# A change to a kernel

A Trainium2 kernel in Tile. Each change is traced through the code before it is run; then its result is given, and at the end why.

## The inputs

From the reference program:

~~~python
D_MODEL = 1024
BATCH = 1
SEQ = 512
DEPTH = 2
DEC_BATCH = 8
DEC_SEQ = 16
PAST_LEN = 128
CHUNK = 64
N_META = 16
D_MIX = D_MODEL
DQK = 64
DVA = 2 * DQK
W_A = D_MIX // 2
H_A = W_A // DVA
C_CONV = D_MIX // 4
CONV_W = 31
DK_C = 64
DV_C = 64
H_C = (D_MIX // 4) // DV_C
D_FF = 2816
FFN_CONV_W = 3
N_BUCKETS = 32
MAX_DIST = 128
Q_BLOCK = 128
REC_BLOCK = 16
EPS = 1e-6
NEG = -1e30
IN_SIZES = (H_A * 2 * DQK, H_A * 2 * DQK, W_A, 2 * C_CONV, H_C * DK_C, H_C * DV_C, H_C * DK_C, H_C * DV_C)
IN_COLS = sum(IN_SIZES)
kernel_name = "hymba_diffattn_conformer_hgrn2_stream"
_drawn_inputs = setup_inputs
def setup_inputs(seed: int = 0) -> dict:
    key = jax.random.key(seed)
    ks = jax.random.split(key, 40)
    def nrm(k, shape, s):
        return jax.random.normal(k, shape, jnp.float32) * s
    return {
        'x_prompt': nrm(ks[0], (BATCH, SEQ, D_MODEL), 1.0),
        'x_sample': nrm(ks[1], (DEC_BATCH, DEC_SEQ, D_MODEL), 1.0),
        'cache_k': nrm(ks[2], (DEPTH, DEC_BATCH, PAST_LEN, H_A, 2, DQK), 1.0),
        'cache_v': nrm(ks[3], (DEPTH, DEC_BATCH, PAST_LEN, H_A, DVA), 1.0),
        'state_conv': nrm(ks[4], (DEPTH, DEC_BATCH, CONV_W - 1, C_CONV), 0.5),
        'state_hgrn': nrm(ks[5], (DEPTH, DEC_BATCH, H_C, DK_C, DV_C), 0.3),
        'state_ffn': nrm(ks[6], (DEPTH, DEC_BATCH, FFN_CONV_W - 1, D_FF), 0.7),
        'meta_tokens': nrm(ks[7], (N_META, D_MODEL), 1.0),
        'rel_bias': nrm(ks[8], (N_BUCKETS, H_A), 0.5),
        'g_mix': 1.0 + nrm(ks[9], (DEPTH, D_MODEL), 0.02),
        'w_in': nrm(ks[10], (DEPTH, D_MODEL, IN_COLS), D_MODEL ** -0.5),
        'g_q': 1.0 + nrm(ks[11], (DEPTH, DQK), 0.02),
        'g_k': 1.0 + nrm(ks[12], (DEPTH, DQK), 0.02),
        'lam_q1': nrm(ks[13], (DEPTH, DQK), 0.1),
        'lam_k1': nrm(ks[14], (DEPTH, DQK), 0.1),
        'lam_q2': nrm(ks[15], (DEPTH, DQK), 0.1),
        'lam_k2': nrm(ks[16], (DEPTH, DQK), 0.1),
        'g_diff': 1.0 + nrm(ks[17], (DEPTH, W_A), 0.02),
        'conv_w': nrm(ks[18], (DEPTH, CONV_W, C_CONV), CONV_W ** -0.5),
        'conv_b': nrm(ks[19], (DEPTH, C_CONV), 0.02),
        'ln_g': 1.0 + nrm(ks[20], (DEPTH, C_CONV), 0.02),
        'ln_b': nrm(ks[21], (DEPTH, C_CONV), 0.02),
        'lb_logits': nrm(ks[22], (DEPTH, H_C * DK_C), 0.5),
        'g_hgrn': 1.0 + nrm(ks[23], (DEPTH, H_C * DV_C), 0.02),
        'w_out': nrm(ks[24], (DEPTH, D_MIX, D_MODEL), D_MIX ** -0.5),
        'g_ffn': 1.0 + nrm(ks[25], (DEPTH, D_MODEL), 0.02),
        'w_up': nrm(ks[26], (DEPTH, D_MODEL, 2 * D_FF), D_MODEL ** -0.5),
        'ffn_conv_w': nrm(ks[27], (DEPTH, FFN_CONV_W, D_FF), FFN_CONV_W ** -0.5),
        'ffn_conv_b': nrm(ks[28], (DEPTH, D_FF), 0.02),
        'w_down': nrm(ks[29], (DEPTH, D_FF, D_MODEL), D_FF ** -0.5),
        'g_final': 1.0 + nrm(ks[30], (D_MODEL,), 0.02),
    }
def setup_inputs(seed=0):
    import zlib
    import numpy as np
    out = dict(_drawn_inputs(seed))
    spreads = {}
    factors = {'g_q': 3.919,
     'g_k': 2.912,
     'g_diff': 4.077,
     'conv_b': 3.295,
     'ln_g': 6.049,
     'ln_b': 6.304,
     'g_hgrn': 7.573,
     'ffn_conv_b': 4.15,
     'g_final': 2.77}
    for name, (base, spread) in spreads.items():
        noise = np.random.default_rng([zlib.crc32(name.encode()), seed]).standard_normal(out[name].shape)
        drawn = base * np.exp(spread * noise) if base else spread * noise
        out[name] = __import__('jax').numpy.asarray(drawn.astype(out[name].dtype))
    for name, factor in factors.items():
        out[name] = (out[name] * factor).astype(out[name].dtype)
    return out
~~~

## The kernel

This version passes the check below. Parts that the changes do not touch are left out, as marked.

~~~python
import math
from contextlib import ExitStack
import numpy as np
import concourse.bass as bass
import concourse.tile as tile
from concourse import mybir
from concourse._compat import with_exitstack
F32 = mybir.dt.float32
F32R = mybir.dt.float32r
I32 = mybir.dt.int32
AF = mybir.ActivationFunctionType
ALU = mybir.AluOpType
AX = mybir.AxisListType
D = 1024
NM = 16
TP = 528
NS = 8
SL = 16
T = 656
HC = 328
PAST = 128
DFF = 2816
NFF = 22
CW = 31
EPS = 1e-6
NEG = -1e30
LS = 656
NSLOT = 53
NPOOL = 8
TPS = 2
NU = 3
FE = 2
FE2 = 2
NR = 3
QES = (0, 0)
NPG = 2
FFN = "V1 G2 V2 S0 G3 D0 V3 G4 V4 G5 V5 S1 G6 D1 V6 G7 V7 G8 V8 G9 V9 S2 G10 V10 S3 D2"
FR = 12
BK = 24
ORDER = "k0 q0 v0 z0 i0 c0 b0 a0 b1 a1 k1 q1 v1 z1 i1 c1 k2 q2 v2 g0 g1 k3 q3 v3"
NW = 4
PARTS = ((0, 6), (6, 6), (12, 6), (18, 4))
CA, CB, CC = ((0, 328), (328, 656)), ((12, 334), (334, 656)), ((16, 336), (336, 656))
NE = 7
LEVELS = (1, 2, 4, 8, 16, 32, 64)
KORD = [4, 5, 6, 7, 0, 1, 2, 3]
COLS, NCOL = {}, 0
for _n, _w in (("id", 128), ("b64", 128), ("g_mix", 16), ("g_ffn", 16), ("g_fin", 8), ("g_hgrn", 4), ("ln_g", 4),
               ("g_q", 2), ("g_k", 2), ("g_diff", 8), ("ln_b", 4), ("conv_b", 4), ("lb", 4), ("ffn_b", 44), ("cvw", 124),
               ("fcw", 132), ("mk", 6 * 64), ("sm", 8), ("sel", 96), ("own", 24), ("cm", 2)):
    COLS[_n] = (NCOL, _w)
    NCOL += _w
NGAIN = 52
def constants():
# ... lines 55 to 68 left out
    n = np.arange(24)
    cst["own"] = (3 * (n // 8) + s3[:, None] == n % 8) & (s3[:, None] < 3)
    cst["cm"] = np.stack([c == 0, c == 1], axis=1)
    rel = np.arange(LS) - 527
# ... lines 73 to 78 left out
def pack(x):
    x = {k: np.asarray(v) for k, v in x.items()}
    cst, onehot = constants()
    def ch(a):
        return a.reshape(-1, 128).T
    small = dict(cst)
    for nm, src in (("g_mix", "g_mix"), ("g_ffn", "g_ffn"), ("g_fin", "g_final"), ("g_hgrn", "g_hgrn"), ("ln_g", "ln_g"),
                    ("g_diff", "g_diff"), ("ln_b", "ln_b"), ("conv_b", "conv_b"), ("lb", "lb_logits"),
                    ("ffn_b", "ffn_conv_b"), ("cvw", "conv_w"), ("fcw", "ffn_conv_w")):
        small[nm] = ch(x[src])
    small["g_q"] = np.concatenate([x["g_q"].T, x["g_q"].T])
    small["g_k"] = np.concatenate([x["g_k"].T, x["g_k"].T])
# ... lines 91 to 99 left out
    def blk(w, order=None):
        l, k, n = w.shape
        w = w.reshape(l, k // 128, 128, n // 128, 128)
        if order is not None:
            w = w[:, order]
        return w.transpose(0, 3, 2, 1, 4).reshape(l, n // 128, 128, k)
# ... lines 106 to 110 left out
OUTS = [("y", (8, 128, T - NM)), ("k", (2, 4, 128, T)), ("v", (2, 4, 128, T)), ("conv", (2, 2, 128, 270)),
        ("hgrn_p", (2, 2, 128, 64)), ("hgrn_s", (2, 2, 128, NS * 64)), ("ffn", (2, 128, NFF * 18))]
def unpack(r):
    y = r["y"].reshape(D, T - NM).T
    k = r["k"].transpose(0, 3, 1, 2).reshape(2, T, 4, 2, 64)
    v = r["v"].transpose(0, 3, 1, 2)
    conv = r["conv"].reshape(2, 256, 9, 30).transpose(0, 2, 3, 1)
    hp = r["hgrn_p"].reshape(2, 1, 4, 64, 64)
    hs = r["hgrn_s"].reshape(2, 4, 64, NS, 64).transpose(0, 3, 1, 2, 4)
    ffn = r["ffn"].reshape(2, 128, NFF, 9, 2).transpose(0, 3, 4, 2, 1).reshape(2, 9, 2, DFF)
    out = (y[:TP - NM].reshape(1, 512, D), y[TP - NM:].reshape(NS, SL, D),
           k[:, :TP].reshape(2, 1, TP, 4, 2, 64), v[:, :TP].reshape(2, 1, TP, 4, 128), conv[:, :1], hp, ffn[:, :1],
           k[:, TP:].reshape(2, NS, SL, 4, 2, 64), v[:, TP:].reshape(2, NS, SL, 4, 128), conv[:, 1:], hs, ffn[:, 1:])
    return tuple(np.ascontiguousarray(a) for a in out)
def dims(ap, *d, off=0):
    return bass.AP(ap.tensor, ap.offset + off, [list(ap.ap[0])] + [list(x) for x in d])
@with_exitstack
def trunk_kernel(ctx: ExitStack, tc: tile.TileContext, i: dict, o: dict, depth: int = 2):
    nc = tc.nc
    ctx.enter_context(nc.allow_non_contiguous_dma(reason="head and state slices"))
    const = ctx.enter_context(tc.tile_pool(name="const", bufs=1))
    wraw = ctx.enter_context(tc.tile_pool(name="wraw", bufs=NR))
    wsp = ctx.enter_context(tc.tile_pool(name="wsp", bufs=NW))
    wcb = ctx.enter_context(tc.tile_pool(name="wcb", bufs=NU))
    slots = ctx.enter_context(tc.tile_pool(name="slots", bufs=NSLOT))
    evs = ctx.enter_context(tc.tile_pool(name="evs", bufs=NE))
    small = ctx.enter_context(tc.tile_pool(name="small", bufs=8))
    psd = ctx.enter_context(tc.tile_pool(name="psd", bufs=3, space=bass.MemoryType.PSUM))
    psb = ctx.enter_context(tc.tile_pool(name="psb", bufs=5, space=bass.MemoryType.PSUM))
    V, A, G, PE = nc.vector, nc.scalar, nc.gpsimd, nc.tensor
    def S(name, dt=F32):
        return slots.tile([128, T], dt, tag="S", name=name)
    def SE(name):
        return evs.tile([128, 674], F32, tag="E", name=name)
    def PB(name):
        return psb.tile([128, 512], F32, tag="b", name=name)
    def PD(name):
        return psd.tile([128, 512], F32, tag="d", name=name)
    QE = [(A.copy, V.tensor_copy, G.tensor_copy)[n] for n in QES]
    HV = [slice(0, HC), slice(HC, T)]
    cst = const.tile([128, NCOL], F32, name="cst")
    xs = [S(f"x{m}") for m in range(8)]
    xdr = tc.dram_tile([8, 128, T], F32, name="x_scr")
    def sm_(name):
        c, w = COLS[name]
        return cst[:, c:c + w]
    ident, b64 = sm_("id"), sm_("b64")
    def mask(n):
        c = COLS["mk"][0] + (n - 1) * 64
        return cst[:, c:c + 64]
    onesd = const.tile([128, 3, 128], F32, name="onesd")
    for n, val in enumerate((1.0 / D, 1.0 / 128, 1.0 / 256)):
        G.memset(onesd[:, n], val)
    epsb = const.tile([128, 1], F32, name="epsb")
    G.memset(epsb, EPS)
    warm = const.tile([128, 1], F32, name="warm")
    A.activation(out=warm, in_=epsb, func=AF.Square)
    g0 = COLS["g_mix"][0]
    gs = cst[:, g0:g0 + NGAIN]
    nc.sync.dma_start(out=gs, in_=i["cst"][:, g0:g0 + NGAIN])
    V.tensor_scalar(out=gs, in0=gs, scalar1=-0.5, scalar2=None, op0=ALU.mult)
    def par(name, k):
        c = COLS[name][0] + k
        return cst[:, c:c + 1]
    cvw = sm_("cvw")
    fcw = sm_("fcw").rearrange("p (l n) -> p l n", l=2)
    neglam = const.tile([128, 2], F32, name="neglam")
    cvec = const.tile([128, 2], F32, name="cvec")
    lb = const.tile([128, 2, 2], F32, name="lb")
    omlb = const.tile([128, 2, 2], F32, name="omlb")
    gdl = const.tile([128, 8], F32, name="gdl")
    BS8 = const.tile([96, 4, 144], F32, name="BS8")
    scr = tc.dram_tile([4, 128, LS], F32, name="bias_scr")
    def setup():
# ... lines 185 to 192 left out
        lsum = const.tile([128, 2, 2], F32, name="lsum")
        V.tensor_reduce(out=lsum, in_=lprod, op=ALU.add, axis=AX.X)
        lexp = const.tile([128, 2, 2], F32, name="lexp")
        A.activation(out=lexp, in_=lsum, func=AF.Exp)
        V.tensor_tensor(out=neglam, in0=lexp[:, 1], in1=lexp[:, 0], op=ALU.subtract)
        for l in range(2):
            V.tensor_scalar(out=neglam[:, l:l + 1], in0=neglam[:, l:l + 1],
# ... lines 200 to 203 left out
        lbe = const.tile([128, 2, 2], F32, name="lbe")
        lbt = const.tile([128, 2], F32, name="lbt")
        lbl = sm_("lb").rearrange("p (l t) -> p l t", l=2)
        V.tensor_tensor(out=lbt, in0=lbl[:, 0], in1=lbl[:, 1], op=ALU.max)
        for l in range(2):
            V.tensor_tensor(out=lbe[:, l], in0=lbl[:, l], in1=lbt, op=ALU.subtract)
        A.activation(out=lbe, in_=lbe, func=AF.Exp)
        V.tensor_tensor(out=lbt, in0=lbe[:, 0], in1=lbe[:, 1], op=ALU.add)
        V.reciprocal(out=lbt, in_=lbt)
        V.memset(lb[:, 0], 0.0)
        V.tensor_tensor(out=lb[:, 1], in0=lbe[:, 1], in1=lbt, op=ALU.mult)
        V.tensor_scalar(out=omlb, in0=lb, scalar1=-1.0, scalar2=1.0, op0=ALU.mult, op1=ALU.add)
        for l in range(2):
            V.tensor_scalar(out=gdl[:, 4 * l:4 * l + 4], in0=sm_("g_diff")[:, 4 * l:4 * l + 4],
                            scalar1=-0.5 * (1.0 - (0.8 - 0.6 * math.exp(-0.3 * l))), scalar2=None, op0=ALU.mult)
        relb = const.tile([32, 4], F32, name="relb")
        nc.sync.dma_start(out=relb, in_=i["rel_bias"])
        oh = S("oh")
        nc.sync.dma_start(out=oh[:32, :LS], in_=i["onehot"])
        rb = S("rb")
        V.tensor_scalar(out=rb[:32, :4], in0=relb, scalar1=8.0, scalar2=None, op0=ALU.mult)
        fs = S("fs")
        for c in range(2):
            ps = PB(f"bps{c}")
            PE.matmul(ps[:4, :HC], lhsT=rb[:32, :4], rhs=oh[:32, HV[c]], start=True, stop=True)
            A.copy(fs[:4, HV[c]], ps[:4, :HC])
        nc.sync.dma_start(out=scr, in_=dims(fs[:4], (0, 128), (1, LS)))
        for s3 in range(3):
            for c in range(2):
                r0 = 32 * s3 + 16 * c
                nc.sync.dma_start(out=BS8[r0:r0 + 16],
                                  in_=bass.AP(scr.tensor, scr.offset + 399, [[LS - 1, 16], [128 * LS, 4], [1, 144]]))
    qx = [const.tile([128, 9, 2, 16], F32, name=f"qx{n}") for n in range(2)]
    for t in qx:
        G.memset(t, 0.0)
    GPW = 2 + TP + NS * 18
    def norm_r(ones, srcs, nm, cc=CA):
        r = S(f"r_{nm}")
        t = S(f"rt_{nm}")
        for c, (a, b) in enumerate(cc):
            ps = PB(f"np_{nm}{c}")
            n = b - a
            for j, s in enumerate(srcs):
                PE.matmul(ps[:, :n], lhsT=ones, rhs=s[:, a:b], start=j == 0, stop=j == len(srcs) - 1)
            A.activation(out=r[:, a:b], in_=ps[:, :n], func=AF.Abs_reciprocal_sqrt, bias=epsb, scale=1.0)
            A.activation(out=t[:, a:b], in_=r[:, a:b], func=AF.Square)
            V.scalar_tensor_tensor(out=t[:, a:b], in0=ps[:, :n], scalar=EPS, in1=t[:, a:b], op0=ALU.add, op1=ALU.mult)
        a, b = cc[0][0], cc[-1][1]
        V.scalar_tensor_tensor(out=r[:, a:b], in0=t[:, a:b], scalar=-3.0, in1=r[:, a:b], op0=ALU.add, op1=ALU.mult)
        return r
    def split(src, g, nm, a=0):
        hi = S(f"hi_{nm}", F32R)
        lo = S(f"lo_{nm}", F32R)
        if g is None:
            A.copy(hi[:, a:T], src[:, a:T])
            V.tensor_tensor(out=lo[:, a:T], in0=src[:, a:T], in1=hi[:, a:T].bitcast(F32), op=ALU.subtract)
        else:
            A.activation(out=hi[:, a:T], in_=src[:, a:T], func=AF.Identity, scale=g)
            V.scalar_tensor_tensor(out=lo[:, a:T], in0=src[:, a:T], scalar=g, in1=hi[:, a:T].bitcast(F32), op0=ALU.mult,
                                   op1=ALU.subtract)
        return hi, lo
    def w_load(w, k0, kt, parts=None):
        raw = wraw.tile([128, 8, 128], F32, tag="raw", name="raw")
        for a, b in parts or ((0, kt),):
            nc.sync.dma_start(out=raw[:, a:b], in_=w[:, (k0 + a) * 128:(k0 + b) * 128].rearrange("p (k n) -> p k n", n=128))
        return raw
    def w_split(raw, kt, a=0):
        half = 4 if kt in (4, 8) else 3
        units = []
        while a < kt:
            n = min(half, kt - a)
            hi = wsp.tile([128, 4, 128], F32R, tag="whi", name="whi")
            lo = wsp.tile([128, 4, 128], F32R, tag="wlo", name="wlo")
            A.copy(hi[:, :n], raw[:, a:a + n])
            V.tensor_tensor(out=lo[:, :n], in0=raw[:, a:a + n], in1=hi[:, :n].bitcast(F32), op=ALU.subtract)
            units += [(hi, lo, m) for m in range(n)]
            a += n
        return units
    def weights(w, k0, kt):
        return w_split(w_load(w, k0, kt), kt)
    def mm3(ps, unit, rr, ab, first, last):
        whi, wlo, n = unit
        hi, lo = rr
        a, b = ab
        for j, (ww, r) in enumerate(((whi, hi), (whi, lo), (wlo, hi))):
            PE.matmul(ps[:, :b - a], lhsT=ww[:, n], rhs=r[:, a:b], start=first and j == 0, stop=last and j == 2)
    def gemm1(units, ks, rhs, nm, ab, P=PD):
        ps = P(f"d_{nm}")
        for k in range(len(ks)):
            mm3(ps, units[k], rhs[ks[k]], ab, k == 0, k == len(ks) - 1)
        return ps
    def gemm(units, ks, rhs, nm, cc=CA, P=PD):
        return [gemm1(units, ks, rhs, f"{c}_{nm}", cc[c], P) for c in range(2)]
    def gemm_group(unit_lists, ks, rhs, nm, cc=CA):
        ps = [[PD(f"e0_{nm}"), PD(f"e1_{nm}")], [PD(f"e2_{nm}"), PB(f"e3_{nm}")], [PB(f"e4_{nm}"), PB(f"e5_{nm}")]]
        last = len(ks) - 1
        for k in range(len(ks)):
            for m, units in enumerate(unit_lists):
                for c in range(2):
                    mm3(ps[m][c], units[k], rhs[ks[k]], cc[c], k == 0, k == last)
        return ps
    def evict_r(ps, r, nm):
        t = SE(nm)
        for c, (a, b) in enumerate(CA):
            V.tensor_tensor(out=t[:, a:b], in0=ps[c][:, :b - a], in1=r[:, a:b], op=ALU.mult)
        return t
    sq_acc = {}
    def sq_add(m, ab=(0, T)):
        a, b = ab
        sq = S(f"sq{m}")
        A.activation(out=sq[:, a:b], in_=xs[m][:, a:b], func=AF.Square)
        if m == 0:
            sq_acc["t"] = sq
        else:
            t = sq_acc["t"]
            (V if m == 7 else G).tensor_tensor(out=t[:, a:b], in0=t[:, a:b], in1=sq[:, a:b], op=ALU.add)
    def add_x(m, ps, cc=CA):
        for c, (a, b) in enumerate(cc):
            V.tensor_tensor(out=xs[m][:, a:b], in0=ps[c][:, :b - a], in1=xs[m][:, a:b], op=ALU.add)
    def x_out(m):
        nc.sync.dma_start(out=xdr[m], in_=xs[m][:, :T])
    def x_in(m, xsrc):
        xs[m] = S(f"x{m}")
        nc.sync.dma_start(out=xs[m][:, :T], in_=xsrc[m])
    def tok_major(src, nm):
        ps = PB(f"tm_{nm}")
        for j in range(4):
            PE.transpose(ps[:, j * 128:(j + 1) * 128], src[:, j * 128:(j + 1) * 128], ident)
        ps2 = PB(f"tm2_{nm}")
        PE.transpose(ps2[:, :128], src[:, 528:656], ident)
        PE.transpose(ps2[:16, 128:256], src[:, 512:528], ident)
        t = S(f"tok_{nm}")
        A.copy(t[:, :512], ps)
        A.copy(t[:, 512:640], ps2[:, :128])
        t2 = small.tile([16, 128], F32, tag="tok2", name="tok2", bufs=2)
        A.copy(t2, ps2[:16, 128:256])
        return t, t2
    def attention(l, h, got, mix):
        def norm_qk(e, nm, gn, sq):
            rr = norm_r(b64, [sq], f"{nm}n{l}{h}")
            V.scalar_tensor_tensor(out=e[:, :T], in0=e[:, :T], scalar=par(gn, l), in1=rr[:, :T], op0=ALU.mult, op1=ALU.mult)
        def square(e, nm):
            sq = S(f"{nm}sq{l}{h}")
            A.activation(out=sq[:, :T], in_=e[:, :T], func=AF.Square)
            return sq
        while ("k", h) not in got:
# ... lines 350 to 369 left out
        P, AT = {}, {}
        def scores(t):
            nk = 144 + 128 * t
            q0 = 16 + 128 * t
            mx = small.tile([128, 4], F32, tag="mx", name="mx")
            sm = small.tile([128, 2], F32, tag="sm", name="sm")
            p = [S(f"p{c}_{l}{h}{t}") for c in range(2)]
            nn = 1 if t < 3 else 2
            w = nk // nn
            ps = PB(f"sc{l}{h}{t}") if t == 0 else None
            for c in range(2):
                for n in range(nn):
                    if t > 0:
                        ps, o0 = PB(f"sc{l}{h}{t}{c}{n}"), 0
                    else:
                        o0 = c * 256
                    PE.matmul(ps[:, o0:o0 + w], lhsT=q[64 * c:64 * c + 64, q0:q0 + 128],
                              rhs=k[64 * c:64 * c + 64, n * w:(n + 1) * w], start=True, stop=True)
                    V.tensor_tensor_reduce(out=p[c][:, n * w:(n + 1) * w], in0=ps[:, o0:o0 + w],
                                           in1=E8[:, TP - nk + n * w:TP - nk + (n + 1) * w], op0=ALU.add, op1=ALU.max,
                                           accum_out=mx[:, n * 2 + c:n * 2 + c + 1], scale=0.125, scalar=-3.0e38)
            if nn == 2:
                V.tensor_tensor(out=mx[:, 0:2], in0=mx[:, 0:2], in1=mx[:, 2:4], op=ALU.max)
            V.tensor_scalar(out=mx[:, 0:2], in0=mx[:, 0:2], scalar1=-1.0, scalar2=None, op0=ALU.mult)
            for c in range(2):
                A.activation(out=p[c][:, :nk], in_=p[c][:, :nk], func=AF.Exp, bias=mx[:, c:c + 1], scale=1.0,
                             accum_out=sm[:, c:c + 1])
            V.reciprocal(out=sm, in_=sm)
# ... lines 398 to 402 left out
        def turn(t):
            nk = 144 + 128 * t
            p = P.pop(t)
            aT = S(f"aT{l}{h}{t}")
            ps = PB(f"aTp{l}{h}{t}")
            for j in range(t + 1):
                PE.transpose(ps[:, j * 128:(j + 1) * 128], p[:, j * 128:(j + 1) * 128], ident)
            ps2 = PB(f"aTq{l}{h}{t}")
            PE.transpose(ps2[:16, :128], p[:, nk - 16:nk], ident)
            A.copy(aT[:, :(t + 1) * 128], ps[:, :(t + 1) * 128])
            A.copy(aT[:16, 512:640], ps2[:16, :128])
            AT[t] = aT
        def pv(t):
            q0 = 16 + 128 * t
            aT = AT.pop(t)
            po = PB(f"po{l}{h}{t}")
            for j in range(t + 1):
                PE.matmul(po[:, :128], lhsT=vt[:, j * 128:(j + 1) * 128], rhs=aT[:, j * 128:(j + 1) * 128], start=j == 0,
                          stop=False)
            if t < 3:
                PE.matmul(po[:, :128], lhsT=vt[:16, (t + 1) * 128:(t + 2) * 128], rhs=aT[:16, 512:640], start=False, stop=True)
            else:
                PE.matmul(po[:, :128], lhsT=vt2, rhs=aT[:16, 512:640], start=False, stop=True)
            A.copy(oh_[:, q0:q0 + 128], po[:, :128])
        x = qx[h % 2]
        kp, vp = [], []
        def past(nm, lst):
            for g in range(2):
                t = S(f"{nm}{l}{h}{g}")
                nc.sync.dma_start(out=t[:, :512], in_=i[nm][l, h, :, g * 512:(g + 1) * 512])
                lst.append(t)
        sv = {}
        def s_scores():
            ps = PB(f"ss{l}{h}")
            for s in range(9):
                g, s3 = s // 3, s % 3
                kk = min(s, 7)
                own = k[:, 528 + 16 * s:544 + 16 * s] if s < 8 else k[:, 0:16]
                out = ps[32 * s3:32 * s3 + 32, g * 144:g * 144 + 144]
                lq = x[:, s].rearrange("p c t -> p (c t)")
                PE.matmul(out[:, :128], lhsT=lq, rhs=kp[kk // 4][:, (kk % 4) * 128:(kk % 4) * 128 + 128], start=True, stop=True)
                PE.matmul(out[:, 128:], lhsT=lq, rhs=own, start=True, stop=True)
            pw = S(f"pw{l}{h}")
            pwv = pw[:96, :432].rearrange("p (g n) -> p g n", g=3)
# ... lines 447 to 449 left out
            mx = small.tile([128, 3], F32, tag="mx3", name="mx3")
            sm = small.tile([128, 3], F32, tag="sm3", name="sm3")
            V.tensor_reduce(out=mx[:96], in_=pwv, op=ALU.max, axis=AX.X)
            V.tensor_scalar(out=mx[:96], in0=mx[:96], scalar1=-0.125, scalar2=None, op0=ALU.mult)
            for g in range(3):
                A.activation(out=pwv[:, g], in_=pwv[:, g], func=AF.Exp, bias=mx[:96, g:g + 1], scale=0.125,
                             accum_out=sm[:96, g:g + 1])
            V.reciprocal(out=sm[:96], in_=sm[:96])
# ... lines 458 to 463 left out
            for g in range(3):
                V.tensor_tensor(out=pov[:, g], in0=dims(pw[:96, g * 144 + 128:], (0, 8), (1, 16)),
                                in1=dims(sm_("own")[:96, 8 * g:], (1, 8), (0, 16)), op=ALU.mult)
            sv.update(pwv=pwv, po=po, selw=selw)
        def s_turn():
            pwv, po, selw = sv["pwv"], sv["po"], sv["selw"]
            ps = PB(f"sa{l}{h}")
            for g in range(3):
                n = 3 if g < 2 else 2
                PE.matmul(ps[:, g * 96:g * 96 + 32 * n], lhsT=pwv[:, g, :128], rhs=selw[:, g, :32 * n], start=True, stop=True)
                PE.matmul(ps[:, 256 + g * 48:256 + g * 48 + 16 * n], lhsT=po[:96, g * 128:(g + 1) * 128],
                          rhs=selw[:, g].rearrange("p (s t) -> p s t", t=32)[:, :n, :16], start=True, stop=True)
            PE.matmul(ps[:16, 384:400], lhsT=pwv[:, 2, 128:144], rhs=selw[:, 2, 64:80], start=True, stop=True)
            a = S(f"sA{l}{h}")
            A.copy(a[:, :384], ps[:, :384])
            A.copy(a[:16, 384:400], ps[:16, 384:400])
            sv["a"] = a
        def s_pv():
            a = sv["a"]
            ps = PB(f"so{l}{h}")
            for s in range(8):
                PE.matmul(ps[32 * (s % 4):32 * (s % 4) + 32, (s // 4) * 128:(s // 4) * 128 + 128], lhsT=a[:, s * 32:(s + 1) * 32],
                          rhs=vp[s // 4][:, (s % 4) * 128:(s % 4) * 128 + 128], start=True, stop=True)
            t = S(f"sot{l}{h}")
            A.copy(t[:, :256], ps[:, :256])
            sv["t"] = t
        def s_out():
            a, t = sv["a"], sv["t"]
            ps = PB(f"sp{l}{h}")
            PE.matmul(ps[:, :128], lhsT=vt[:, 512:640], rhs=a[:, 256:384], start=True, stop=True)
            PE.matmul(ps[:, 128:144], lhsT=vt[:16, 0:128], rhs=a[:16, 384:400], start=True, stop=True)
            for g in range(2):
                PE.transpose(ps[:, 256 + g * 128:384 + g * 128], t[:, g * 128:(g + 1) * 128], ident)
            A.copy(oh_[:, 528:656], ps[:, :128])
            A.copy(oh_[:, 0:16], ps[:, 128:144])
            os_ = oh_[:, 528:656].rearrange("p (s t) -> p s t", s=8)
            V.tensor_tensor(out=os_, in0=ps[:, 256:512].rearrange("p (s t) -> p s t", s=8)[:, :, :16], in1=os_, op=ALU.add)
# ... lines 501 to 531 left out
        V.tensor_tensor(out=oh_[:, :T], in0=oh_[:, :T], in1=rr[:, :T], op=ALU.mult)
        mix[h] = oh_, gdl[:, 4 * l + h:4 * l + h + 1]
    def conv(l, t, got, accs):
        while ("gb", t) not in got or ("ga", t) not in got:
            yield
        ga, gb = got["ga", t], got["gb", t]
        A.activation(out=gb[:, :T], in_=gb[:, :T], func=AF.Sigmoid)
        u = S(f"u{l}{t}")
        ust = S(f"us{l}{t}")[:, :NS * 46].rearrange("p (s n) -> p s n", s=8)
        nc.sync.dma_start(out=ust[:, :, 0:30], in_=i["state_conv"][l, t].rearrange("p (s n) -> p s n", s=8))
        G.memset(u[:, 0:30], 0.0)
        V.tensor_tensor(out=u[:, 30:30 + TP], in0=ga[:, :TP], in1=gb[:, :TP], op=ALU.mult)
        V.tensor_tensor(out=ust[:, :, 30:46], in0=ga[:, TP:T].rearrange("p (s n) -> p s n", s=8),
                        in1=gb[:, TP:T].rearrange("p (s n) -> p s n", s=8), op=ALU.mult)
        cc = S(f"cvc{l}{t}")
        A.copy(cc[:, :30], u[:, TP:TP + 30])
        G.tensor_copy(cc[:, 30:270].rearrange("p (s n) -> p s n", s=8), ust[:, :, 16:46])
        nc.sync.dma_start(out=o["conv"][l, t], in_=cc[:, :270])
        yield
        acc, acc2 = S(f"cva{l}{t}"), S(f"cvb{l}{t}")
        def tap(j):
            wj = cvw[:, l * 62 + j * 2 + t:l * 62 + j * 2 + t + 1]
            return wj, u[:, j:j + TP], ust[:, :, j:j + 16]
        def halves(a):
            return a[:, :TP], a[:, TP:T].rearrange("p (s n) -> p s n", s=8)
        NV = CW - NPOOL
        pool_at = {n * NV // NPOOL: NV + n for n in range(NPOOL)}
        for j in range(NV):
            wj, up, us_ = tap(j)
            ap_, as_ = halves(acc)
            if j == 0:
                cb = par("conv_b", 2 * l + t)
                V.tensor_scalar(out=ap_, in0=up, scalar1=wj, scalar2=cb, op0=ALU.mult, op1=ALU.add)
                V.tensor_scalar(out=as_, in0=us_, scalar1=wj, scalar2=cb, op0=ALU.mult, op1=ALU.add)
            else:
                V.scalar_tensor_tensor(out=ap_, in0=up, scalar=wj, in1=ap_, op0=ALU.mult, op1=ALU.add)
                V.scalar_tensor_tensor(out=as_, in0=us_, scalar=wj, in1=as_, op0=ALU.mult, op1=ALU.add)
            if j in pool_at:
                wj, up, us_ = tap(pool_at[j])
                dst = acc2 if j == 0 else S(f"cvt{l}{j}{t}")
                dp, ds = halves(dst)
                A.activation(out=dp, in_=up, func=AF.Copy, scale=wj)
# ... lines 574 to 578 left out
        V.tensor_tensor(out=acc[:, :T], in0=acc[:, :T], in1=acc2[:, :T], op=ALU.add)
# ... lines 580 to 602 left out
    def hgrn(l, p, got, mix):
# ... lines 604 to 608 left out
        A.activation(out=f[:, :T], in_=z[:, :T], func=AF.Sigmoid)
        A.activation(out=kk[:, :T], in_=z[:, :T], func=AF.Sigmoid, scale=-1.0)
# ... lines 611 to 626 left out
        vm = small.tile([16, 128], F32, tag="vm", name="vm", bufs=2)
# ... lines 628 to 632 left out
        atm = small.tile([16, 2, 16], F32, tag="atm", name="atm", bufs=2)
        def later(x, h):
            return x.rearrange("p (b two t) -> p b two t", two=2, t=h)[:, :, 1]
        def spread(n):
            h = LEVELS[n]
            lo_, n_ = (0, T) if h <= 8 else (16, 512)
            for hh, eng in enumerate(QE):
                pr = slice(64 * hh, 64 * hh + 64)
                eng(qos[n % 2][pr, hh * HC:hh * HC + n_ // 2].rearrange("p (b t) -> p b t", t=h), later(q[pr, lo_:lo_ + n_], h))
        def level(n):
            h = LEVELS[n]
            mk, qo = mask(n).bitcast(I32), qos[n % 2]
            m0 = 8 if h <= 8 else 0
            both = lambda j, n: dims(qo[:, j:], (HC, 2), (1, n))
            ps = PB(f"hl{l}{p}{n}")
            for c in range(4):
                PE.matmul(ps[:, c * 128:(c + 1) * 128], lhsT=kk[:, 16 + 128 * c:144 + 128 * c], rhs=both(m0 + 64 * c, 64),
                          start=True, stop=True)
            if h <= 8:
                ps2 = PB(f"hm{l}{p}{n}")
                PE.matmul(ps2[:, :128], lhsT=kk[:, 528:656], rhs=both(264, 64), start=True, stop=True)
                PE.matmul(ps2[:16, 128:144], lhsT=kk[:, 0:16], rhs=both(0, 8), start=True, stop=True)
            for hh in range(2):
                V.copy_predicated(out=later(att[hh][:, :512], h), mask=dims(mk, (0, 4), (1, 64)),
# ... lines 657 to 661 left out
        V.tensor_tensor(out=prod[:, :T], in0=q[:, :T], in1=kk[:, :T], op=ALU.mult)
        V.tensor_tensor(out=q[:, :T], in0=q[:, :T], in1=f[:, :T], op=ALU.mult)
        even, odd = (lambda a: dims(a, (2, HC))), (lambda a: dims(a, (2, HC), off=1))
        prod2 = S(f"hps{l}{p}")
        V.tensor_tensor(out=prod2[:, :HC], in0=even(kk), in1=odd(q), op=ALU.mult)
        yield
        od = S(f"hod{l}{p}")
        for c in range(2):
            ps = PB(f"hd{l}{p}{c}")
            PE.matmul(ps[:, :HC], lhsT=b64, rhs=prod[:, HV[c]], start=True, stop=True)
            V.scalar_tensor_tensor(out=od[:, HV[c]], in0=ps[:, :HC], scalar=64.0, in1=iv[:, HV[c]], op0=ALU.mult, op1=ALU.mult)
        ps = PB(f"hd{l}{p}2")
        PE.matmul(ps[:, :HC], lhsT=b64, rhs=prod2[:, :HC], start=True, stop=True)
        V.scalar_tensor_tensor(out=prod2[:, :HC], in0=ps[:, :HC], scalar=64.0, in1=even(iv), op0=ALU.mult, op1=ALU.mult)
        V.tensor_tensor(out=odd(od), in0=odd(od), in1=prod2[:, :HC], op=ALU.add)
        totals = {1: f[:, :T]}
        for n, h in enumerate(LEVELS):
# ... lines 679 to 687 left out
            if n > 0:
                level(n)
            lo_, n_ = (0, T) if h <= 8 else (16, 512)
            nb = n_ // (2 * h)
            tv = totals[h].rearrange("p (b two) -> p b two", two=2)
            qv = q[:, lo_:lo_ + n_].rearrange("p (b two t) -> p b two t", b=nb, two=2)
            kv = kk[:, lo_:lo_ + n_].rearrange("p (b two t) -> p b two t", b=nb, two=2)
            nt = S(f"tot{l}{p}{h}") if h <= 2 else small.tile([128, nb], F32, tag=f"tot{nb}", name="tot", bufs=2)
# ... lines 696 to 704 left out
            if h == 8:
                t16 = nt
                totals[16] = nt[:, 1:33]
            else:
                totals[2 * h] = nt[:, :nb]
            if h == 32:
# ... lines 711 to 713 left out
        t128 = totals[128]
        kt = S(f"hkt{l}{p}")
        ps = PB(f"hkp{l}{p}")
        for c in range(4):
# ... lines 718 to 720 left out
        PE.transpose(ps2[:16, 128:256], kk[:, 0:16], ident)
        A.copy(kt[:, :512], ps)
        A.copy(kt[:, 512:640], ps2[:, :128])
        km = small.tile([16, 128], F32, tag="km", name="km", bufs=2)
        A.copy(km, ps2[:16, 128:256])
        otok = small.tile([128, 128], F32, tag="otok", name="otok", bufs=2)
        smask = sm_("sm")
        vxs = []
        for hh in range(2):
            pr = slice(64 * hh, 64 * hh + 64)
            ps = PB(f"hsi{l}{p}{hh}")
            PE.matmul(ps, lhsT=q[pr, 528:656], rhs=s0[pr, :512], start=True, stop=True)
            tmp = S(f"hst{l}{p}{hh}")
            V.tensor_tensor(out=tmp[:, :512].rearrange("p (s v) -> p s v", s=8), in0=ps.rearrange("p (s v) -> p s v", s=8),
# ... lines 735 to 744 left out
        ps0 = PB(f"hs0{l}{p}")
        PE.matmul(ps0[:, :128], lhsT=km, rhs=vm, start=True, stop=True)
        ps = PB(f"hsc{l}{p}")
        for c in range(4):
            cs = slice(c * 128, (c + 1) * 128)
            PE.matmul(ps[:, cs], lhsT=kt[:, cs], rhs=vt[:, cs], start=True, stop=True)
        for hh in range(2):
            pr = slice(64 * hh, 64 * hh + 64)
# ... lines 753 to 762 left out
        for hh in range(2):
            PE.matmul(pst[64 * hh:64 * hh + 64], lhsT=kt[:, 512 + 64 * hh:576 + 64 * hh], rhs=vxs[hh][:, :512], start=True,
                      stop=True)
        s1 = S(f"s1{l}{p}")
        G.tensor_tensor(out=s1[:, :512].rearrange("p (s v) -> p s v", s=8),
                        in0=s0[:, :512].rearrange("p (s v) -> p s v", s=8), in1=dims(t16[:, 33:41], (1, 8), (0, 64)), op=ALU.mult)
        V.tensor_tensor(out=s1[:, :512], in0=s1[:, :512], in1=pst, op=ALU.add)
# ... lines 770 to 772 left out
        for c in range(4):
            cs = slice(c * 128, (c + 1) * 128)
            for hh in range(2):
                pr = slice(64 * hh, 64 * hh + 64)
                PE.matmul(po[pr, cs], lhsT=vt[:, c * 128 + 64 * hh:c * 128 + 64 * hh + 64], rhs=att[hh][:, cs],
                          start=True, stop=False, skip_group_check=True)
            PE.matmul(po[:, cs], lhsT=sall[:, c], rhs=q[:, 16 + 128 * c:144 + 128 * c], start=False, stop=True,
                      skip_group_check=True)
        pq = PB(f"hq{l}{p}")
        for hh in range(2):
            pr = slice(64 * hh, 64 * hh + 64)
            PE.matmul(pq[pr, :128], lhsT=vt[:, 512 + 64 * hh:576 + 64 * hh], rhs=att[hh][:, 512:640], start=True,
                      stop=False, skip_group_check=True)
        PE.matmul(pq[:, :128], lhsT=otok, rhs=ident, start=False, stop=True, skip_group_check=True)
        for hh in range(2):
            pr = slice(64 * hh, 64 * hh + 64)
            PE.matmul(pq[pr, 128:144], lhsT=vm[:, pr], rhs=atm[:, hh], start=True, stop=True, skip_group_check=True)
        oc = S(f"hoc{l}{p}")
        V.tensor_tensor(out=oc[:, 16:528], in0=po, in1=od[:, 16:528], op=ALU.add)
        V.tensor_tensor(out=oc[:, 528:656], in0=pq[:, :128], in1=od[:, 528:656], op=ALU.add)
        V.tensor_tensor(out=oc[:, 0:16], in0=pq[:, 128:144], in1=od[:, 0:16], op=ALU.add)
        sq = S(f"hsq{l}{p}")
        A.activation(out=sq[:, :T], in_=oc[:, :T], func=AF.Square)
        while ("gc", p) not in got:
            yield
        gc = got["gc", p]
        A.activation(out=gc[:, :T], in_=gc[:, :T], func=AF.Silu)
        yield
        rr = norm_r(b64, [sq], f"hn{l}{p}")
        V.tensor_tensor(out=oc[:, :T], in0=oc[:, :T], in1=rr[:, :T], op=ALU.mult)
        V.scalar_tensor_tensor(out=oc[:, :T], in0=oc[:, :T], scalar=par("g_hgrn", 2 * l + p), in1=gc[:, :T], op0=ALU.mult,
                               op1=ALU.mult)
        mix[6 + p] = oc, None
    def ffn_state(l):
        gpast = S(f"gpast{l}")[:, :NFF * 16]
        nc.sync.dma_start(out=gpast, in_=i["state_ffn"][l])
        return gpast.rearrange("p (f n) -> p f n", f=NFF)
    def combos(ra, rb):
        raw = dict(a1=ra[:, :4], a2=ra[:, 4:], b1=rb[:, :4], b2=rb[:, 4:])
        def comb(x, y, op):
            t = wcb.tile([128, 4, 128], F32, tag="wcb", name="wcb")
            G.tensor_tensor(out=t, in0=x, in1=y, op=op)
            return t
        def unit(x):
            hi = wsp.tile([128, 4, 128], F32R, tag="whi", name="whi")
            lo = wsp.tile([128, 4, 128], F32R, tag="wlo", name="wlo")
            A.copy(hi, x)
            V.tensor_tensor(out=lo, in0=x, in1=hi.bitcast(F32), op=ALU.subtract)
            return [(hi, lo, m) for m in range(4)]
        yield unit(raw["a1"])
        yield unit(raw["a2"])
        s1 = comb(raw["b1"], raw["b2"], ALU.add)
        s2 = comb(s1, raw["a1"], ALU.subtract)
        yield unit(s2)
        yield unit(comb(raw["a1"], raw["b1"], ALU.subtract))
        yield unit(raw["b2"])
        yield unit(s1)
        yield unit(comb(raw["a2"], s2, ALU.subtract))
    def strassen(wa, wb, tm, nm, w, dst):
        us = S(f"us_{nm}")
# ... lines 833 to 835 left out
        def put(i, c, ps, u):
            for out, a, b, v in dst(i, c):
                V.tensor_tensor(out=out, in0=v(ps[:, a:b]), in1=v(u[:, a:b]), op=ALU.add)
        units = combos(w_load(wa, 0, 8), w_load(wb, 0, 8))
        def prod(n):
            un = next(units)
            ps = PD(f"d_{nm}{n}")
            for k in range(4):
                mm3(ps, un[k], tm[k][n], (0, w), k == 0, k == 3)
            return ps
        A.copy(u1, prod(0)[:, :w])
        put(0, 0, prod(1), u1)
        ps = prod(2)
        V.tensor_tensor(out=u2, in0=ps[:, :w], in1=u1, op=ALU.add)
        ps = prod(3)
        V.tensor_tensor(out=u3, in0=ps[:, :w], in1=u2, op=ALU.add)
        put(1, 0, prod(4), u3)
        ps = prod(5)
        V.tensor_tensor(out=u4, in0=ps[:, :w], in1=u2, op=ALU.add)
        put(1, 1, ps, u3)
        put(0, 1, prod(6), u4)
    def factors(l, r, cc):
        (a0, a1), (b0, b1) = cc
        w = a1 - a0
        src = []
        for k in range(4):
            for m in (k, k + 4):
# ... lines 863 to 869 left out
            t2, t4 = t[:, :w], t[:, HC:HC + w]
            G.tensor_tensor(out=t1, in0=b12, in1=b11, op=ALU.subtract)
            G.tensor_tensor(out=t2, in0=b22, in1=t1, op=ALU.subtract)
            src.append((b11, b21, t2, t3, t4, t1, b22))
        out = [[] for k in range(4)]
        for n in range(7):
            for k in range(4):
                b11, b21, t2, t3, t4, t1, b22 = src[k]
                if n == 1:
                    G.tensor_tensor(out=t3, in0=b22, in1=xs[k][:, b0:b1], op=ALU.subtract)
                    G.tensor_tensor(out=t4, in0=b21, in1=t2, op=ALU.subtract)
                x = src[k][n]
                t = S(f"fh{l}{k}{n}", F32R)
                hi, lo = t[:, :w], t[:, HC:HC + w]
                A.copy(hi, x)
                V.tensor_tensor(out=lo, in0=x, in1=hi.bitcast(F32), op=ALU.subtract)
                out[k].append((hi, lo))
            yield out
    def by_stream(x):
        return x.rearrange("p (s n) -> p s n", s=8)
    def gate_in(l, ft, gpast, a0):
        g = SE(f"gp{l}{ft}")
        if a0 == 0:
            G.memset(g[:, 0:2], 0.0)
        gs = by_stream(g[:, 2 + TP:])
        G.tensor_copy(gs[:, :, 0:2], by_stream(gpast[:, ft]))
        return g, gs
    def gate_out(l, ft, g, gs, gout, a0):
        G.tensor_copy(gout[:, ft, 0:2], g[:, TP:TP + 2])
        G.tensor_copy(by_stream(gout[:, ft, 2:18]), gs[:, :, 16:18])
        n = GPW - 2
        a = SE(f"ga{l}{ft}")
        fw = lambda j: fcw[:, l, j * NFF + ft:j * NFF + ft + 1]
        A.activation(out=a[:, a0:n], in_=g[:, 2 + a0:2 + n], func=AF.Identity, bias=par("ffn_b", l * NFF + ft), scale=fw(2))
        V.scalar_tensor_tensor(out=a[:, a0:n], in0=g[:, 1 + a0:1 + n], scalar=fw(1), in1=a[:, a0:n], op0=ALU.mult, op1=ALU.add)
        V.scalar_tensor_tensor(out=a[:, a0:n], in0=g[:, a0:n], scalar=fw(0), in1=a[:, a0:n], op0=ALU.mult, op1=ALU.add)
        A.activation(out=a[:, a0:n], in_=a[:, a0:n], func=AF.Gelu_apprx_tanh)
        return a, dims(a[:, TP + 2:], (18, 8), (1, 16))
    same = lambda x: x
    def gate_dst(g, gs, cc):
        (c0, c1), (d0, d1) = cc
        n0 = TP - d0
        return [[(g[:, 2 + c0:2 + c1], 0, c1 - c0, same)],
                [(g[:, 2 + d0:2 + TP], 0, n0, same), (gs[:, :, 2:18], n0, n0 + 128, by_stream)]]
    ks8 = list(range(8))
    for l in range(depth):
        w = i["w_in"][l]
        cols = {"z": 2048, "i": 2304, "qc": 2560, "gc": 2816, "gb": 1792, "ga": 1536, "k": 512, "q": 0, "v": 1024}
        long = {"c": "qc", "g": "gc", "a": "ga", "b": "gb"}
        order = [(long.get(n[0], n[0]), int(n[1])) for n in ORDER.split()]
        col = [cols[a] // 128 + b for a, b in order]
        xsrc = i["x"] if l == 0 else xdr
        got, mix = {}, {}
        hs = []
        if l == 0:
            nc.sync.dma_start(out=xs[0][:, :T], in_=i["x"][0])
            raws = [w_load(w[col[n]], 0, 8, ((0, 4),)) for n in range(3)]
            for m in range(1, 4):
                nc.sync.dma_start(out=xs[m][:, :T], in_=i["x"][m])
            for n in range(3):
                nc.sync.dma_start(out=raws[n][:, 4:], in_=w[col[n], :, 512:].rearrange("p (k n) -> p k n", n=128))
            for m in range(4, 8):
                nc.sync.dma_start(out=xs[m][:, :T], in_=i["x"][m])
            w3 = []
            for m in range(8):
                hs.append(split(xs[m], par("g_mix", m), f"h{l}{m}"))
                if m == 0:
                    w3 = [w_split(raws[n], 4) for n in range(3)]
                if m == 2:
                    w3 = [w3[n] + w_split(raws[n], 8, 4) for n in range(3)]
                sq_add(m)
        else:
            w3 = [weights(w[col[n]], 0, 8) for n in range(3)]
            for m in range(8):
                hs.append(split(xs[m], par("g_mix", 8 * l + m), f"h{l}{m}"))
                x_out(m)
        r = norm_r(onesd[:, 0], [sq_acc["t"]], f"h{l}")
        ps3 = gemm_group(w3, ks8, hs, f"i{l}")
        if l == 0:
            setup()
        nxt = weights(w[col[3]], 0, 8)
        for n in range(3):
            got[order[n]] = evict_r(ps3[n], r, f"e{l}{n}")
        front = [hgrn(l, 0, got, mix), hgrn(l, 1, got, mix)] + [attention(l, h, got, mix) for h in range(4)]
        accs = {}
        back = [conv(l, 0, got, accs), conv(l, 1, got, accs), conv_norm(l, accs, mix)]
        def advance(gens):
            for g in list(gens):
                try:
                    next(g)
                except StopIteration:
                    gens.remove(g)
        gpast = None
        for n in range(3, 24):
            advance(front)
            ps = gemm(nxt, ks8, hs, f"i{l}{n}")
            got[order[n]] = evict_r(ps, r, f"e{l}{n}")
            if n < 23:
                nxt = weights(w[col[n + 1]], 0, 8)
            advance(back)
            if n >= FR:
                advance(front)
            if n >= BK:
                advance(back)
        wo = i["w_out"][l]
        cx, cy = (CB, CC) if l == depth - 1 else (CA, CA)
        ka, kb = KORD[:6], KORD[6:]
        while any(k not in mix for k in ka):
            advance(front)
            advance(back)
        nxt = weights(wo[0], 0, 6)
        for k in ka:
            mix[k] = split(*mix[k], f"mx{l}{k}")
        for m in range(8):
            advance(front)
            x_in(m, xsrc)
            ps = gemm(nxt, ka, mix, f"oa{l}{m}", cx)
            add_x(m, ps, cx)
            nxt = weights(wo[m + 1], 0, 6) if m < 7 else weights(wo[0], 6, 2)
            advance(front)
        while front:
# ... lines 991 to 996 left out
        for m in range(8):
# ... lines 998 to 1002 left out
            if m < 7:
                nxt = weights(wo[m + 1], 6, 2)
        r = norm_r(onesd[:, 0], [sq_acc["t"]], f"h2{l}", cx)
        w3 = [weights(wu[n], 0, 8) for n in (0, 1, NFF)]
        ps3 = gemm_group(w3, ks8, hs, f"u{l}", cx)
        gout = S(f"gout{l}")[:, :NFF * 18].rearrange("p (f n) -> p f n", f=NFF)
        wd = i["w_down"][l]
# ... lines 1010 to 1014 left out
        def plain_gate(ft, ps):
            g, gs_ = gate_in(l, ft, gpast, a0)
            for c, dd in enumerate(gate_dst(g, gs_, cx)):
                for out, a, b, v in dd:
                    V.tensor_tensor(out=out, in0=v(ps[c][:, a:b]), in1=v(r[:, cx[c][0] + a:cx[c][0] + b]), op=ALU.mult)
            gates[ft] = gate_out(l, ft, g, gs_, gout, a0)
# ... lines 1021 to 1024 left out
        for ft in range(2):
            ps = ps3[2] if ft == 0 else gemm(weights(wu[NFF + 1], 0, 8), ks8, hs, f"v{l}1", cx, PB)
            a, av = gates.pop(ft)
            G.tensor_tensor(out=a[:, a0:TP], in0=a[:, a0:TP], in1=r[:, a0:TP], op=ALU.mult)
# ... lines 1029 to 1035 left out
        for ft in range(2, 2 + NPG):
            plain_gate(ft, gemm(weights(wu[ft], 0, 8), ks8, hs, f"g{l}{ft}", cx))
        for tm in fac:
            pass
        def up_gate(p):
            fts = (2 * p, 2 * p + 1)
            gg = [gate_in(l, ft, gpast, a0) for ft in fts]
            strassen(wu[fts[0]], wu[fts[1]], tm, f"g{l}{p}", cw, lambda n, c: gate_dst(*gg[n], cx)[c])
            for ft, (g, gs_) in zip(fts, gg):
                gates[ft] = gate_out(l, ft, g, gs_, gout, a0)
        def up_val(p):
            fts = (2 * p, 2 * p + 1)
            vv = [S(f"gv{l}{ft}") for ft in fts]
            strassen(wu[NFF + fts[0]], wu[NFF + fts[1]], tm, f"v{l}{p}", cw,
                     lambda n, c: [(vv[n][:, cx[c][0]:cx[c][1]], 0, cw, same)])
            for ft, v in zip(fts, vv):
                a, av = gates.pop(ft)
                G.tensor_tensor(out=v[:, a0:TP], in0=v[:, a0:TP], in1=a[:, a0:TP], op=ALU.mult)
                vs_ = by_stream(v[:, TP:T])
                G.tensor_tensor(out=vs_, in0=vs_, in1=av, op=ALU.mult)
                vals[ft] = v
        def val_split(n):
            f0, nf = PARTS[n]
            for ft in range(f0, f0 + nf):
                gts[ft] = split(vals.pop(ft), None, f"g{l}{ft}", a0)
        def down(n, last=False):
            f0, nf = PARTS[n]
            ks = list(range(f0, f0 + nf))
            for m in range(8):
                if n == 0:
                    x_in(m, xdr)
                add_x(m, gemm(weights(wd[m], f0, nf), ks, gts, f"dn{l}{n}{m}", cy), cy)
                if last:
                    sq_add(m)
# ... lines 1070 to 1073 left out
        if l < depth - 1:
            down(3, True)
    f0, nf = PARTS[3]
    ks = list(range(f0, f0 + nf))
    ys = [SE(f"y{m}") for m in range(8)]
    for c, ab in enumerate(CC):
        a, b = ab
        for m in range(8):
            ps = gemm1(weights(wd[m], f0, nf), ks, gts, f"fin{c}{m}", ab)
            V.tensor_tensor(out=xs[m][:, a:b], in0=ps[:, :b - a], in1=xs[m][:, a:b], op=ALU.add)
            sq_add(m, ab)
            A.activation(out=ys[m][:, a:b], in_=xs[m][:, a:b], func=AF.Copy, scale=par("g_fin", m))
        r = norm_r(onesd[:, 0], [sq_acc["t"]], f"fin{c}", (ab,))
        for m in range(8):
            (G if m in (2, 5, 7) else V).tensor_tensor(out=ys[m][:, a:b], in0=ys[m][:, a:b], in1=r[:, a:b], op=ALU.mult)
            (nc.scalar if m % 2 else nc.sync).dma_start(out=o["y"][m, :, a - NM:b - NM], in_=ys[m][:, a:b])
def kernel(**inputs):
    import concourse.bacc as _bacc
    from concourse.bass_utils import run_bass_kernel_spmd as _run
    nc = _bacc.Bacc("TRN2", target_bir_lowering=False, num_devices=1)
    arrays, ins, outs = {}, {}, {}
    for name, a in pack(inputs).items():
        arrays[f"in_{name}"] = a
        ins[name] = nc.dram_tensor(f"in_{name}", a.shape, mybir.dt.from_np(a.dtype), kind="ExternalInput").ap()
    for name, shape in OUTS:
        outs[name] = nc.dram_tensor(f"out_{name}", shape, F32, kind="ExternalOutput").ap()
    with tile.TileContext(nc) as tc:
        trunk_kernel(tc, ins, outs)
    r = _run(nc, [arrays], core_ids=[0])
    return unpack({name: r.results[0][f"out_{name}"] for name, _ in OUTS})
~~~

## The check

Each version is built for the chip and then run in the instruction-level simulator with its race detector on. The run must end, and the outputs must be finite and agree with the reference within bounds. A version can fail by a data race, a semaphore race, a deadlock, NaN or inf, wrong values, a read of memory that it has not written, or a refusal by the build. The simulator fills memory that was never written with NaN and refuses most reads of bytes that still belong to an earlier tile. Tile gives a tile its slot at its first write; tiles of one tag take their slots in the order in which the code first writes them, while other ready work may be reordered; a deadlock over slots is found when the kernel is built. The race detector takes semaphore waits and drains, with what follows from them, as order. Queue order serves between TensorE's matmuls and transposes, except in the row-tile case below; on another engine it does not order a compute instruction's write after an earlier compute instruction's read, whatever the distance. It also counts as data races, when nothing orders them, two engines on one PSUM bank and 32-partition quadrant, reads included; two matmuls from different row tiles of one tiling mode into one bank and quadrant; and two Pool instructions in which different Q7 cores both read or both write the same 16 partitions, the cores being counted from each operand's start partition. A wait on an engine's compute instruction covers its earlier compute instructions. Most reads of SBUF or PSUM bytes last written under another tensor's name are refused, padding included.

## Change 1, to the kernel above

~~~diff
--- before.py
+++ after.py
@@ -251,6 +251,10 @@
         a, b = cc[0][0], cc[-1][1]
         V.scalar_tensor_tensor(out=r[:, a:b], in0=t[:, a:b], scalar=-3.0, in1=r[:, a:b], op0=ALU.add, op1=ALU.mult)
         return r
+    start = {"on": False}
+    def seq(ins):
+        if start["on"]:
+            tc.keep_in_program_order(ins)
     def split(src, g, nm, a=0):
         hi = S(f"hi_{nm}", F32R)
         lo = S(f"lo_{nm}", F32R)
@@ -258,29 +262,34 @@
             A.copy(hi[:, a:T], src[:, a:T])
             V.tensor_tensor(out=lo[:, a:T], in0=src[:, a:T], in1=hi[:, a:T].bitcast(F32), op=ALU.subtract)
         else:
-            A.activation(out=hi[:, a:T], in_=src[:, a:T], func=AF.Identity, scale=g)
-            V.scalar_tensor_tensor(out=lo[:, a:T], in0=src[:, a:T], scalar=g, in1=hi[:, a:T].bitcast(F32), op0=ALU.mult,
-                                   op1=ALU.subtract)
+            seq(A.activation(out=hi[:, a:T], in_=src[:, a:T], func=AF.Identity, scale=g))
+            seq(V.scalar_tensor_tensor(out=lo[:, a:T], in0=src[:, a:T], scalar=g, in1=hi[:, a:T].bitcast(F32), op0=ALU.mult,
+                                       op1=ALU.subtract))
         return hi, lo
     def w_load(w, k0, kt, parts=None):
         raw = wraw.tile([128, 8, 128], F32, tag="raw", name="raw")
         for a, b in parts or ((0, kt),):
             nc.sync.dma_start(out=raw[:, a:b], in_=w[:, (k0 + a) * 128:(k0 + b) * 128].rearrange("p (k n) -> p k n", n=128))
         return raw
-    def w_split(raw, kt, a=0):
+    def unit_s(name):
+        return S(name, F32R)[:, :512].rearrange("p (k n) -> p k n", n=128)
+    def w_split(raw, kt, a=0, own=False):
         half = 4 if kt in (4, 8) else 3
         units = []
         while a < kt:
             n = min(half, kt - a)
-            hi = wsp.tile([128, 4, 128], F32R, tag="whi", name="whi")
-            lo = wsp.tile([128, 4, 128], F32R, tag="wlo", name="wlo")
-            A.copy(hi[:, :n], raw[:, a:a + n])
-            V.tensor_tensor(out=lo[:, :n], in0=raw[:, a:a + n], in1=hi[:, :n].bitcast(F32), op=ALU.subtract)
+            if own:
+                hi, lo = unit_s("ghi"), unit_s("glo")
+            else:
+                hi = wsp.tile([128, 4, 128], F32R, tag="whi", name="whi")
+                lo = wsp.tile([128, 4, 128], F32R, tag="wlo", name="wlo")
+            seq(A.copy(hi[:, :n], raw[:, a:a + n]))
+            seq(V.tensor_tensor(out=lo[:, :n], in0=raw[:, a:a + n], in1=hi[:, :n].bitcast(F32), op=ALU.subtract))
             units += [(hi, lo, m) for m in range(n)]
             a += n
         return units
-    def weights(w, k0, kt):
-        return w_split(w_load(w, k0, kt), kt)
+    def weights(w, k0, kt, own=False):
+        return w_split(w_load(w, k0, kt), kt, 0, own)
     def mm3(ps, unit, rr, ab, first, last):
         whi, wlo, n = unit
         hi, lo = rr
@@ -931,12 +940,15 @@
             for m in range(4, 8):
                 nc.sync.dma_start(out=xs[m][:, :T], in_=i["x"][m])
             w3 = []
+            start["on"] = True
             for m in range(8):
                 hs.append(split(xs[m], par("g_mix", m), f"h{l}{m}"))
                 if m == 0:
                     w3 = [w_split(raws[n], 4) for n in range(3)]
-                if m == 2:
-                    w3 = [w3[n] + w_split(raws[n], 8, 4) for n in range(3)]
+                if m == 3:
+                    w3 = [w3[n] + w_split(raws[n], 8, 4, True) for n in range(3)]
+            start["on"] = False
+            for m in range(8):
                 sq_add(m)
         else:
             w3 = [weights(w[col[n]], 0, 8) for n in range(3)]
~~~

### Trace

1. The diff, hunk by hunk.
- Hunk 1: adds `start` and `seq`, which calls `tc.keep_in_program_order(ins)` while `start["on"]` is true.
- Hunk 2, `split`: the two instructions of the scaled branch (ScalarE `hi`, VectorE `lo`) pass through `seq`.
- Hunk 2, `w_split`: new `unit_s` gives a `[128, 4, 128]` F32R view of a tag "S" tile. With `own`, `hi` and `lo` come from `slots` instead of `wsp` (tags "whi", "wlo", `NW = 4`). Both instructions pass through `seq`. `weights` gains `own`, default False.
- Hunk 3, layer 0: `start["on"]` covers the loop over `m`. The second-half `w_split` moves from `m == 2` to `m == 3` with `own=True`. All `sq_add(m)` calls move to a loop of their own.

2. Why was the old form free of deadlock, and does the new form depend on the same thing? The old code made 3 "whi" tiles at `m == 0` and 3 at `m == 2`, six against 4 slots. Tiles 5 and 6 had to wait until `gemm_group` finished k = 0..3, which needs `hs[0..3]`. `hs[3]` was written later in the code, so it ran only through reordering. In the new code the second half leaves `wsp`. At `m == 0`, `w_split(raw, 4)` has `half = 4`, `a = 0`, `n = 4`: one pair per call, three calls, 3 of 4 slots in each tag. No ordered instruction waits on a `wsp` slot.

3. Shapes and indices of the `own` units. `w_split(raws[n], 8, 4, True)`: `half = 4`, `a = 4`, `n = min(4, 4) = 4`, one trip.
- `S(name, F32R)[:, :512]` lies inside 656 columns and rearranges to `[128, 4, 128]`.
- `hi[:, :4]` is written from `raw[:, 4:8]`, and `lo[:, :4]` from `raw[:, 4:8]` minus `hi`.
- `w3[n]` holds 8 units: k = 0 gives (wsp pair, 0), k = 4 gives (S pair, 0), k = 7 gives (S pair, 3).
- `mm3` reads `ww[:, n]`, which is columns 0..127 for k = 4 and 384..511 for k = 7. All were written under the tile's own name. Columns 512..655 are never read.

Values match the old units.

4. Operand legality. ScalarE writes an F32R SBUF tile and VectorE reads `hi[:, :n].bitcast(F32)` with both inputs starting at partition 0. The view has dim 0 as the partition and later steps of 128 and 1 elements inside the 656-element row. The Trainium skill, "SBUF — State Buffer", states that partitions come from dim 0 alone and later dims step along the partition; the largest offset, 511, stays in the row. Each `lhsT` is a contiguous `[128, 128]` slice at a byte offset of 0, 512, 1024 or 1536, aligned to 4 bytes. The names "ghi" and "glo" repeat three times as separate pool tiles, each read only through its own handle.

5. Can the forced order form a cycle with data dependencies? The chain in code order, H for a `split` and W for a `w_split` pair: H0, W0a, W1a, W2a, H1, H2, H3, W0b, W1b, W2b, H4, H5, H6, H7. Each element is one ScalarE write followed by one VectorE instruction that reads it.
- H(m) needs `xs[m]` and `par("g_mix", m)`, made by the DMA into `gs` and `V.tensor_scalar(out=gs, ...)`, both earlier in the code.
- W(n)a needs `raws[n][:, 0:4]`; W(n)b needs the DMA `out=raws[n][:, 4:]`. `wraw` has `NR = 3` slots and holds exactly these three tiles.

Every dependency points backward in code order, whether the chain is kept per engine or across both. The body of `keep_in_program_order` is not printed, and the Trainium skill does not say what it does; the trace takes the name at face value.

6. Slots of tag "S", `NSLOT = 53`. First writes in code order: x0..x7 (8), then H0..H3 (8), the six `own` tiles, H4..H7 (8): 30. Then sq0..sq7 (8): 38. Then `r_h0` and `rt_h0`: 40. Then `lamrow`, `lprod`, `oh`, `rb`, `fs` in `setup`: 45. Even with no release at all, 45 fits in 53. No write in the chain waits for a slot. The six `own` tiles are released after the k = 7 matmuls, which need no later "S" tile, so the peak in the generators afterwards keeps its old count once `gemm_group` ends.

7. The moved `sq_add`. It reads `xs[m]`, which `split` only reads; with no release by then, the data is intact. The sq tiles now follow `lo_h07` in the tag's first-write order, so sq0 is scheduled after the chain. Does the chain need anything from sq? It does not: H and W take only `xs`, `cst` and `raws`. Trip 0 sets `sq_acc["t"] = sq`, trips 1..6 add on GpSimd, trip 7 adds on VectorE. Each add reads and writes all 128 partitions from partition 0, so each Q7 core keeps its own 16. The sum is formed in the same order, and `norm_r` gets the same tile.

8. TensorE and PSUM. `norm_r` takes two `PB` tiles, `gemm_group` takes three `PD` and three `PB`: 3 of 3 and 5 of 5. No slot is short.
- If tag "b" is first written in code order, `np_h00` and `np_h01` precede `e3`, so the `e3` matmuls wait for the sq sum. That sum needs no matmul, and neither the chain nor the sq tiles wait for a slot (steps 2 and 6), so the wait ends.
- `setup` then asks for `bps0`, a sixth `PB` tile; it gets the slot of `np_h00`, released after `V.scalar_tensor_tensor(out=t[:, a:b], in0=ps[:, :n], ...)`.
- The accumulation flags `k == 0` and `k == last` are untouched.

9. The following `nxt = weights(w[col[3]], 0, 8)`. Its `raw` needs a `wraw` slot, freed when W0b has read `raws[0]`. It makes two `wsp` pairs: the first takes slot 4, the second waits for W0a's tiles, released after k = 3 of `gemm_group`. With `start["on"] = False` these instructions are outside the chain. Could the waiting copy block ScalarE ahead of H4? Its slot comes from matmuls that need only H0..H3, and it is later in the code than all of these, so it is likely not placed ahead of work it needs.

10. All other callers. `split(*mix[k], ...)`, `val_split` and layer 1 run with `start["on"]` false, where `seq` does nothing after the instruction is emitted as its argument. `weights` elsewhere passes `w_split(raw, kt, 0, False)`, the old path. Layer 1 still puts six pairs through four `wsp` slots, unchained; they are freed by the matmuls of `gemm_group`, which need `hs`, tiles of another tag. No pool size changes, so SBUF use is the same. No block with waits was removed; every new access is a pool tile whose semaphores Tile generates.

11. Weighing. No fault follows from the printed lines. The riskiest new element is the ordered chain meeting a slot wait at W0b..W2b, which would have closed a cycle through `wsp`; the line `hi, lo = unit_s("ghi"), unit_s("glo")` closes it, with 30 of 53 slots in use at the chain's end. The remaining uncertainty is the builder's handling of `tc.keep_in_program_order`, which no printed line decides. The version is expected to build, finish and give the same values.

Verdict before the run: it passes the check (chance of passing: 85 in 100).

### Result

The version passed the check.

## Why change 1 passed

A near version deadlocked:

~~~text
DeadlockException: Deadlock detected!
Tile atm_9886 (needed by I-10102, InstMemset from kernel.py::691) is waiting for a slot of tag 'atm' (without tag= or offset=, a tile's tag is its name) of pool 'small' (bufs=2); all of that tag's slots are held by atm_2155, atm_726.
Tile whi_168 (needed by I-170, InstTensorCopy from kernel.py::281) is waiting for a slot of tag 'whi' (without tag= or offset=, a tile's tag is its name) of pool 'wsp' (bufs=4); all of that tag's slots are held by whi_140, whi_144, whi_160, whi_164.
[cut]
~~~

From that version to this one:

~~~diff
--- before.py
+++ after.py
@@ -272,11 +272,16 @@
             nc.sync.dma_start(out=raw[:, a:b], in_=w[:, (k0 + a) * 128:(k0 + b) * 128].rearrange("p (k n) -> p k n", n=128))
         return raw
-    def w_split(raw, kt, a=0):
+    def unit_s(name):
+        return S(name, F32R)[:, :512].rearrange("p (k n) -> p k n", n=128)
+    def w_split(raw, kt, a=0, own=False):
         half = 4 if kt in (4, 8) else 3
         units = []
         while a < kt:
             n = min(half, kt - a)
-            hi = wsp.tile([128, 4, 128], F32R, tag="whi", name="whi")
-            lo = wsp.tile([128, 4, 128], F32R, tag="wlo", name="wlo")
+            if own:
+                hi, lo = unit_s("ghi"), unit_s("glo")
+            else:
+                hi = wsp.tile([128, 4, 128], F32R, tag="whi", name="whi")
+                lo = wsp.tile([128, 4, 128], F32R, tag="wlo", name="wlo")
             seq(A.copy(hi[:, :n], raw[:, a:a + n]))
             seq(V.tensor_tensor(out=lo[:, :n], in0=raw[:, a:a + n], in1=hi[:, :n].bitcast(F32), op=ALU.subtract))
@@ -284,6 +289,6 @@
             a += n
         return units
-    def weights(w, k0, kt):
-        return w_split(w_load(w, k0, kt), kt)
+    def weights(w, k0, kt, own=False):
+        return w_split(w_load(w, k0, kt), kt, 0, own)
     def mm3(ps, unit, rr, ab, first, last):
         whi, wlo, n = unit
@@ -942,5 +947,5 @@
                     w3 = [w_split(raws[n], 4) for n in range(3)]
                 if m == 3:
-                    w3 = [w3[n] + w_split(raws[n], 8, 4) for n in range(3)]
+                    w3 = [w3[n] + w_split(raws[n], 8, 4, True) for n in range(3)]
             start["on"] = False
             for m in range(8):
~~~

The risk was a "whi" slot wait inside the ordered chain. `hi, lo = unit_s("ghi"), unit_s("glo")`, selected by `w_split(raws[n], 8, 4, True)`, removes it: the chain takes 3 of 4 "whi" slots, and its 22 "S" tiles with the eight `x` tiles fill 30 of 53 "S" slots.

The near version put six "whi" tiles in the chain; the message shows `whi_168` waiting at `bufs=4`. The ids step by four within each half, with a gap that fits three `split` calls, so it is likely the sixth tile, the first pair already released.

The likely cycle:
- The second and third first-half pairs feed `PB` tiles `e3`, `e4`, `e5`, first written after `norm_r`'s `np_` tiles.
- Those need `sq_acc["t"]`, whose "S" tiles follow `hs[7]`.
- `hs[7]` is chained behind the waiting copy.

The rule: an ordered instruction must not wait for a slot whose release needs work ordered behind it. The slot limit comes from the code and the message, the first-write order per tag from the check's description.

The original kernel also made six "whi" tiles, but unchained, so later `split` and `sq_add` work could pass the waiting copy. The `atm` wait is likely a consequence. Chip behaviour: not run.

The trace in hindsight. Steps 2, 6 and 11 decided it. Step 11 asserted the `wsp` cycle without its route; waiting for `hs[0..3]` alone cannot close it at `m == 3`. The route runs through steps 7 and 8. Step 11's "W0b..W2b" is too wide: W0b takes the fourth slot and, by the message, W1b had its slot, so only W2b was stuck. Step 2 is incomplete in the same way: in the old form the release of the second pair, which feeds `e3`, needs the sq sum as well as `hs[0..3]`.

Step 6 is false in "which need no later "S" tile": the matmuls into `e3`, `e4`, `e5` follow the `np_` tiles, which need the eight later sq tiles. This is harmless at 38 of 53.

Step 6's 45 and step 8's "sixth `PB` tile" rest on left-out `setup` lines; step 9's placement claim guessed at the scheduler. The result settles step 5's doubt: the build accepts `tc.keep_in_program_order` here.

To carry over. When a change forces program order on Tile instructions, count each tag's tiles first written inside the chain against `bufs`. For any that must wait, follow the release through every reader, including the first-write order of PSUM and other tags, to see whether it needs work behind the chain.
